# A change to a kernel

A Trainium2 kernel in raw Bass. Each change is traced through the code before it is run; then its result is given, and at the end why.

## The inputs

From the reference program:

~~~python
D_MODEL = 1024
BATCH = 1
SEQ = 256
DEPTH = 2
CHUNK = 64
Q_BLOCK = 128
ROPE_THETA = 500000.0
NORM_EPS = 1e-6
NEG_INF = -1e30
N_EVEN = (DEPTH + 1) // 2
N_ODD = DEPTH // 2
H_A = 8
Q_LORA = 256
KV_LORA = 128
NOPE_A = 64
ROPE_A = 32
V_A = 64
H_B = 8
DH_B = 64
ROT_B = DH_B // 4
H_IDX = 8
D_IDX = 32
ROT_IDX = D_IDX // 4
TOPK_MAX = 256
EVEN_SPLIT_SIZES = (Q_LORA, KV_LORA, ROPE_A, H_B * DH_B, H_B * DH_B, H_B * DH_B, H_IDX * D_IDX, D_IDX, H_IDX)
IN_EVEN = sum(EVEN_SPLIT_SIZES)
MIX_EVEN = H_A * V_A + H_B * DH_B
H_C = 8
DH_C = 64
ROT_C = DH_C // 4
IN_ODD = 3 * H_C * 2 * DH_C
MIX_ODD = H_C * 2 * DH_C
D_FF = 2816
N_EXP = 8
TOP_E = 2
D_FF_E = 3584
kernel_name = 'hybrid_mla_dsa_diffattn_moe_streaming'
_drawn_inputs = setup_inputs
def setup_inputs(seed: int = 0) -> dict:
    key = jax.random.key(seed)
    keys = jax.random.split(key, 32)
    kl = [keys[i] for i in range(32)]
    f32 = jnp.float32
    def w(i, shape, fan_in):
        return jax.random.normal(kl[i], shape, f32) * fan_in ** -0.5
    def gain(i, shape):
        return 1.0 + 0.02 * jax.random.normal(kl[i], shape, f32)
    E, O = N_EVEN, N_ODD
    return {
        'x': jax.random.normal(kl[0], (BATCH, SEQ, D_MODEL), f32),
        'ev_norm_mix': gain(1, (E, D_MODEL)),
        'ev_w_in': w(2, (E, D_MODEL, IN_EVEN), D_MODEL),
        'ev_g_q_lat': gain(3, (E, Q_LORA)),
        'ev_w_uq': w(4, (E, Q_LORA, H_A * (NOPE_A + ROPE_A)), Q_LORA),
        'ev_g_kv_lat': gain(5, (E, KV_LORA)),
        'ev_w_ukv': w(6, (E, KV_LORA, H_A * (NOPE_A + V_A)), KV_LORA),
        'ev_g_idx_k': gain(7, (E, D_IDX)),
        'ev_w_out': w(8, (E, MIX_EVEN, D_MODEL), MIX_EVEN),
        'ev_norm_ffn': gain(9, (E, D_MODEL)),
        'ev_w_gate': w(10, (E, D_MODEL, D_FF), D_MODEL),
        'ev_w_up': w(11, (E, D_MODEL, D_FF), D_MODEL),
        'ev_w_down': w(12, (E, D_FF, D_MODEL), D_FF),
        'od_norm_mix': gain(13, (O, D_MODEL)),
        'od_w_qkv': w(14, (O, D_MODEL, IN_ODD), D_MODEL),
        'od_lambda_q1': 0.1 * jax.random.normal(kl[15], (O, DH_C), f32),
        'od_lambda_k1': 0.1 * jax.random.normal(kl[16], (O, DH_C), f32),
        'od_lambda_q2': 0.1 * jax.random.normal(kl[17], (O, DH_C), f32),
        'od_lambda_k2': 0.1 * jax.random.normal(kl[18], (O, DH_C), f32),
        'od_g_sub': gain(19, (O, 2 * DH_C)),
        'od_w_out': w(20, (O, MIX_ODD, D_MODEL), MIX_ODD),
        'od_norm_ffn': gain(21, (O, D_MODEL)),
        'od_w_router': w(22, (O, D_MODEL, N_EXP), D_MODEL),
        'od_w_gate_e': w(23, (O, N_EXP, D_MODEL, D_FF_E), D_MODEL),
        'od_w_up_e': w(24, (O, N_EXP, D_MODEL, D_FF_E), D_MODEL),
        'od_w_down_e': w(25, (O, N_EXP, D_FF_E, D_MODEL), D_FF_E),
        'final_norm': gain(26, (D_MODEL,)),
    }
def setup_inputs(seed=0):
    import zlib
    import numpy as np
    out = dict(_drawn_inputs(seed))
    spreads = {}
    factors = {'ev_g_q_lat': 3.838,
     'od_norm_mix': 2.691,
     'final_norm': 22.131,
     'od_lambda_k1': 3.233,
     'od_lambda_k2': 5.143,
     'od_g_sub': 3.308,
     'od_norm_ffn': 3.071}
    for name, (base, spread) in spreads.items():
        noise = np.random.default_rng([zlib.crc32(name.encode()), seed]).standard_normal(out[name].shape)
        drawn = base * np.exp(spread * noise) if base else spread * noise
        out[name] = __import__('jax').numpy.asarray(drawn.astype(out[name].dtype))
    for name, factor in factors.items():
        out[name] = (out[name] * factor).astype(out[name].dtype)
    return out
~~~

## The kernel

This version passes the check below. Parts that the changes do not touch are left out, as marked.

~~~python
import math
from contextlib import ExitStack
import concourse.bass as bass
from concourse import mybir
ALU = mybir.AluOpType
ACT = mybir.ActivationFunctionType
AX = mybir.AxisListType
F32 = mybir.dt.float32
F32R = mybir.dt.float32r
I32 = mybir.dt.int32
U32 = mybir.dt.uint32
P = 128
S, D = 256, 1024
T = S // P
KC = D // P
# ... lines 16 to 20 left out
NOPE, ROPE_A, V_A = 64, 32, 64
DH = 64
Q_LORA, KV_LORA = 256, 128
D_IDX = 32
D_FF, D_FF_E, N_EXP = 2816, 3584, 8
IN_EVEN = 2248
C_Q, C_KV, K_ROPE, Q_B, K_B, V_B, Q_I, K_I, W_I = 0, 256, 384, 416, 928, 1440, 1952, 2208, 2240
# ... lines 28 to 32 left out
RAW, HL = 7, 3
TW = 2048
# ... lines 35 to 37 left out
FFN_STEPS = 6
T_QKV = T_FFN + 33
T_OUT1 = T_QKV + 12
T_MOE = T_OUT1 + 4
RING = 14
WIDTHS = [1024, 1024, 1024, 512]
E_STEPS = len(WIDTHS)
ORDER = [("gate", 0), ("up", 0), ("gate", 1), ("up", 1), ("down", 0), ("gate", 2), ("up", 2), ("down", 1),
# ... lines 46 to 51 stand in the diff
EMPTY = COLS * CAP
LAST = N_EXP - 1
# ... lines 54 to 58 left out
K_ID, K_IOTA, K_TRI, K_HID, K_E, N_CONST = 0, 128, 256, 384, 768, 776
# ... lines 60 to 70 left out
    tiles, i = {}, 0
    for kind, s in ORDER:
        n = 4 if WIDTHS[s] == 1024 else 2
        tiles[kind, s] = list(range(i, i + n))
# ... lines 75 to 77 left out
TILES = job_tiles()
def ring_slot(i):
    return (T_MOE + i) % RAW if i % RING < RAW else i % RING
def trunk(nc, a):
    x_in, consts_in, rope_in, out = a["x"], a["consts"], a["rope"], a["out"]
    with ExitStack() as ctx:
        base = 16512
        limit = 229368
        def at(name, offset, shape, dt=F32):
            return nc.alloc_sbuf_tensor_at(name, shape, dt, offset=offset).ap()
        top = [base]
        def sb(name, shape, dt=F32):
            size = 4
            for n in shape[1:]:
                size *= n
            o = top[0]
            top[0] = (o + size + 31) // 32 * 32
            assert top[0] <= limit, (name, top[0])
            return at(name, o, shape, dt), o
        def sem(name):
            return ctx.enter_context(nc.semaphore(name))
        raw, raw_at = sb("raw", [P, RAW, TW])
        w_hi, _ = sb("w_hi", [P, HL, TW], F32R)
        w_lo, _ = sb("w_lo", [P, HL, TW], F32R)
        xt_lo, xt_lo_at = sb("xt_lo", [P, KC, S], F32R)
        xt_hi, xt_at = sb("xt_hi", [P, KC, S], F32R)
        x, _ = sb("x_sb", [P, T, D])
# ... lines 105 to 107 left out
        qa, qa_at = sb("qa", [P, T, H, NOPE + ROPE_A])
# ... lines 109 to 112 left out
        pr, pr_at = sb("pr", [P, 3, 512])
        pt, _ = sb("pt", [P, 2, 2, P])
        cst, _ = sb("cst", [P, N_CONST])
        rope, _ = sb("rope_sb", [P, T, N_ROT])
        key_mask, _ = sb("key_mask", [P, T, S])
        gains, _ = sb("gains", [P, N_GAINS])
        stat, _ = sb("stat", [P, 96])
        sums, _ = sb("sums", [P, 64])
        peak, _ = sb("peak", [P, 4, 2])
# ... lines 122 to 127 stand in the diff
        xn = at("xn", z_at + 16384, [P, T, D])
        sg = at("sg", z_at, [P, T, 512])
        hh = at("hh", z_at + 4096, [P, T, 512])
        lat_hi = at("lat_hi", qk_at, [P, 3, S], F32R)
# ... lines 132 to 145 left out
        xg = at("xg", xt_at, [P, KC, CAP])
        xg_tok = at("xg_tok", xt_at + 4096, [CAP, D])
        m_sg = at("m_sg", z_at, [P, 768])
        m_hh = at("m_hh", z_at + 4096, [P, 768])
# ... lines 150 to 164 stand in the diff
        wr_2 = at("wr_2", pr_at + 4352, [P, KC, 2 * N_EXP], F32R)
        final_gain = at("final_gain", pr_at, [P, D])
        g_idx = at("g_idx", pr_at + 4096, [P, D_IDX])
        lam_in = at("lam_in", pr_at + 4096 + 128, [P, 4, DH])
# ... lines 169 to 173 left out
        iota_e = cst[:, K_E:K_E + 8]
        ones, _ = sb("ones", [P, P])
        ones_r, _ = sb("ones_r", [P, P], F32R)
        tri_r, _ = sb("tri_r", [P, P], F32R)
        iota_1, _ = sb("iota_1", [P, P])
        chose_r, _ = sb("chose_r", [P, T, 8], F32R)
        hidden = [cst[:, K_HID:K_HID + P], cst[:, K_HID + P:K_HID + P + S]]
        B = [nc.alloc_psum_tensor(f"bank{i}", [P, 512], F32).ap() for i in range(8)]
# ... lines 182 to 193 left out
        tile_used = sem("tile_used")
# ... lines 195 to 243 left out
        logits_copied = sem("logits_copied")
        logits_turned = sem("logits_turned")
# ... lines 246 to 251 stand in the diff
        chosen = sem("chosen")
        gap_ready = sem("gap_ready")
# ... lines 254 to 258 left out
        y_out = sem("y_out")
        y_tail_out = sem("y_tail_out")
        y_part_done = sem("y_part_done")
        y_stored = sem("y_stored")
# ... lines 263 to 265 left out
        routed = sem("routed")
        gate_done = sem("gate_done")
        up_done = sem("up_done")
        down_done = sem("down_done")
        m_silu = sem("m_silu")
        m_h = sem("m_h")
        m_t = sem("m_t")
        m_turned = sem("m_turned")
# ... lines 274 to 276 left out
        xg_ready = sem("xg_ready")
        sel_turned = sem("sel_turned")
        sel_t_ready = sem("sel_t_ready")
        y_hi_ready = sem("y_hi_ready")
        y_lo_ready = sem("y_lo_ready")
        scattered = sem("scattered")
        added = sem("added")
# ... lines 284 to 292 left out
        done = sem("done")
# ... lines 294 to 313 left out
            def down(n):
                return [(4, 512, fd.rearrange("(c p) f -> p c f", p=P)[:, 4 * n:4 * n + 4, 512 * hf:512 * hf + 512])
                        for hf in range(2)]
# ... lines 317 to 342 left out
        def _(sp):
# ... lines 344 to 358 left out
            def load(j, e, first=False, last=False):
                gate_w = a["od_w_gate_e"][0, bass.ds(e, 1)].rearrange("o (c p) f -> p (o c) f", p=P)
                up_w = a["od_w_up_e"][0, bass.ds(e, 1)].rearrange("o (c p) f -> p (o c) f", p=P)
                down_w = a["od_w_down_e"][0, bass.ds(e, 1)].rearrange("o (c p) f -> p (o c) f", p=P)
                for kind, s in ORDER:
                    for k, i in enumerate(TILES[kind, s]):
                        if kind == "down":
                            src = down_w[:, 8 * s + 2 * k:8 * s + 2 * k + 2, :]
                        else:
                            n = TW // WIDTHS[s]
                            src = (gate_w if kind == "gate" else up_w)[:, n * k:n * k + n, 1024 * s:1024 * s + WIDTHS[s]]
                        if i == NEXT_X and not last:
                            sp.wait_ge(rows_sent, 16 * 2 * T)
                            sp.wait_ge(gathered, j * 2 + 2)
                            sp.dma_start(xg_tok, slot_rows[bass.ds((j + 1) * CAP, CAP)]).then_inc(x_rows_landed, 16)
                        slot_i = ring_slot(i)
                        if not first or i >= RING:
                            sp.wait_ge(tile_used, j * JOB + T_MOE + i - RING + 1)
                        elif i < RAW:
                            sp.wait_ge(lo_ready, T_MOE + i - RAW + 1)
                        elif i < RAW + 2 * HL:
                            sp.wait_ge(tile_used, T_MOE)
                        else:
                            sp.wait_ge(logits, 1)
# ... lines 383 to 397 stand in the diff
            sp.wait_ge(stored, 16 * T)
        def small(c, n=16):
            return moe_s[:, c:c + n]
        def pair(c):
            return small(c).rearrange("p (b e) -> p b e", b=T)
        lg, top, gap, pick = pair(0), pair(16), small(32, 2), small(40, 4).rearrange("p (b k) -> p b k", b=T)
        pick_0, tmp, spot = pair(48), pair(64), pair(96)
        picks = small(48, 32).rearrange("p (k b e) -> p b k e", k=2, b=T)
# ... lines 406 to 411 stand in the diff
        def _(act):
            act.dma_start(gain_rows[G_MIX0:G_MIX0 + 8, :], a["ev_norm_mix"][0].rearrange("(c p) -> c p", p=P)).then_inc(mix_landed, 16)
            def hi_part(i, size=None):
                size = size_of[i] if size is None else size
                act.wait_ge(raw_landed[i % RAW], 16 * (i // RAW + 1))
                if i >= HL:
                    act.wait_ge(tile_used, i - HL + 1)
                act.activation(w_hi[:, i % HL, 0:size], raw[:, i % RAW, 0:size], ACT.Copy).then_inc(hi_ready, 1)
            def hi_piece(i, c):
                n = size_of[i] // 4
                if c == 0:
                    act.wait_ge(raw_landed[i % RAW], 16 * (i // RAW + 1))
                    act.wait_ge(tile_used, i - HL + 1)
                part = act.activation(w_hi[:, i % HL, n * c:n * c + n], raw[:, i % RAW, n * c:n * c + n], ACT.Copy)
                if c == 3:
                    part.then_inc(hi_ready, 1)
# ... lines 428 to 730 left out
            for k, (bank, c0, n) in enumerate(FIRST_ROWS):
                act.wait_ge(first_gathered, k + 1)
                one = act.activation(xg[:, c0:c0 + n, :], B[bank][:, 0:n * CAP].rearrange("p (c t) -> p c t", c=n), ACT.Copy)
                if c0 == 0 or c0 + n == KC:
                    one.then_inc(xg_ready, 1)
            def take_next(j):
                for k in range(2):
# ... lines 738 to 765 stand in the diff
                        act.wait_ge(gap_ready, 1)
# ... lines 767 to 797 stand in the diff
                if half:
# ... lines 799 to 804 left out
            for b in range(T):
                act.wait_ge(half_gained, b + 1)
                act.activation(x[:, b, 0:512], gained[:, b], ACT.Copy, scale=stat[:, LAST_MS + b:LAST_MS + b + 1])\
                   .then_inc(done_1 if b else done, 1)
        @block.gpsimd
        def _(pool):
            pool.memset(ones[:, :], 1.0).then_inc(ones_set, 1)
# ... lines 812 to 818 left out
            pool.dma_start(g_idx, a["ev_g_idx_k"].to_broadcast([P, D_IDX])).then_inc(small_landed, 16)
# ... lines 820 to 859 left out
            pool.dma_start(gain_row, a["od_norm_ffn"].to_broadcast([P, D])).then_inc(gain_row_landed, 16)
# ... lines 861 to 868 left out
            def link(ins):
                roped[0] += 1
# ... lines 871 to 884 stand in the diff
                ins = pool.tensor_tensor(picked[:, k], one, row_of, ALU.mult)
            link(ins)
            for w in (4, 2, 1):
                link(pool.tensor_tensor(picked[:, :, :, 0:w], picked[:, :, :, 0:w], picked[:, :, :, w:2 * w], ALU.add))
            pool.tensor_copy(rows[:, 0:2 * T].rearrange("p (b k) -> p k b", b=T), picked[:, :, :, 0]).then_inc(rows_known, 1)
# ... lines 890 to 895 left out
            pool.tensor_copy(over[:, 1:MAX_OVER + 2], number[:, 0:MAX_OVER + 1]).then_inc(overs_listed, 1)
# ... lines 897 to 911 left out
        def _(dve):
            steps = [0]
            def link(ins):
                steps[0] += 1
                ins.then_inc(v_step, 1)
                dve.wait_ge(v_step, steps[0])
# ... lines 918 to 1368 left out
            for b in range(T):
                one = dve.max_index(top_i[:, b], top[:, b], lg[:, b])
# ... lines 1371 to 1374 left out
            dve.tensor_tensor(chose_r[:, :, :], pick_0, tmp, ALU.add).then_inc(chosen, 1)
# ... lines 1376 to 1384 left out
            dve.wait_ge(iota_ready, 1)
            dve.wait_ge(places, 1)
# ... lines 1387 to 1404 stand in the diff
                for b in range(T):
                    for k, one in enumerate((pick_0, tmp)):
                        link(dve.tensor_tensor_reduce(picked[:, 0, b], one[:, b], row_of[:, b], 1.0, 0.0, ALU.mult, ALU.add,
# ... lines 1408 to 1446 stand in the diff
                    one.then_inc(m_h, 1)
                    if last:
                        if s == 0:
                            rows_to_add()
                            select_last()
                        elif s == 1:
                            gates()
# ... lines 1454 to 1471 stand in the diff
                part = x[:, b, 512 * half:512 * half + 512]
# ... lines 1473 to 1482 stand in the diff
            dve.wait_ge(squares, counts["squares"])
            mean = stat[:, LAST_MS:LAST_MS + 2]
            dve.scalar_tensor_tensor(mean, mean, EPS, stat[:, LAST_MS + 2:LAST_MS + 4], ALU.add, ALU.add).then_inc(var_ready, 1)
# ... lines 1486 to 1490 left out
            dve.scalar_tensor_tensor(x[:, 0, 512:], x[:, 0, 512:], stat[:, LAST_MS:LAST_MS + 1], final_gain[:, 512:], ALU.mult, ALU.mult)\
               .then_inc(done, 1)
# ... lines 1493 to 1495 left out
        def _(pe):
            def three(out_ap, l_hi, l_lo, r_hi, r_lo, first, last):
                pe.matmul(out_ap, l_hi, r_hi, start=first, stop=False)
                pe.matmul(out_ap, l_hi, r_lo, start=False, stop=False)
                return pe.matmul(out_ap, l_lo, r_hi, start=False, stop=last)
# ... lines 1501 to 2016 left out
            def turn_next(j):
                pe.wait_ge(x_rows_landed, j * 16 + 16)
                for half in range(2):
                    for c in range(4 * half, 4 * half + 4):
                        m = pe.transpose(B[1 + 2 * half][:, (c % 4) * CAP:(c % 4 + 1) * CAP], xg_tok[:, c * P:c * P + P], ident[0:CAP, 0:CAP])
                    m.then_inc(gathered, 1)
# ... lines 2023 to 2029 stand in the diff
            for bank, c0, n in FIRST_ROWS:
# ... lines 2031 to 2037 stand in the diff
                                 tile_position=(0, 32 * g))
            def landed(j, i):
                before = sum(t % RAW == ring_slot(i) for t in range(T_MOE))
                pe.wait_ge(ring_landed[ring_slot(i)], j * (16 * JOB // RING) + 16 * (before + i // RING + 1))
            def weights(i, chunks):
                return ring[:, ring_slot(i)].rearrange("p (c f) -> p c f", c=chunks)
            def wide(j, kind, s):
                base, done = (0, gate_done) if kind == "gate" else (2, up_done)
                chunks, n = TW // WIDTHS[s], WIDTHS[s] // 4
                tiles = TILES[kind, s]
                touched = set()
                def chunk(kc):
                    if kind == "gate" and s == 0 and kc % 4 == 0 and kc not in touched:
                        pe.wait_ge(xg_ready, 2 * j + kc // 4 + 1)
# ... lines 2052 to 2057 left out
                def three(bank, kc, lo, hi):
                    w = chunk(kc)
                    return [strip(g, bank, 0, xg[:, kc, 32 * g:32 * g + 32], w[:, lo:hi], kc == 0, kc == KC - 1) for g in range(3)]
# ... lines 2061 to 2065 left out
                if s < 3:
# ... lines 2067 to 2070 left out
                    if kind == "up" and s:
                        pe.wait_ge(m_turned, j * E_STEPS + s)
                    for c in range(KC):
                        ends = three(base + 1, c, 2 * n, 3 * n) + [fourth(2, c)]
                        if c % chunks == chunks - 1:
                            ends.pop().then_inc(tile_used, 1)
                else:
                    for c in range(KC):
                        ends = three(base, c, 0, 3 * n)
                        for q, kc in order[3 * c:3 * c + 3]:
                            m = fourth(q, kc)
                            if q == 2 and kc % chunks == chunks - 1:
# ... lines 2083 to 2088 stand in the diff
                return m_ht[:, s % 2, at:at + 32]
            def down(j, s, chunk_range):
                def three(bank, c, w, lo, hi):
                    return [strip(g, bank, 0, h_slice(s, c, g), w[:, lo:hi], s == 0 and c == 0, s == E_STEPS - 1 and c == 3)
                            for g in range(3)]
                def fourth(q, c, w):
                    return strip(3, 4 + q, 0, h_slice(s, c, q), w[:, 768:], s == 0 and c == 0, s == E_STEPS - 1 and c == 3)
                for c in chunk_range:
                    i = TILES["down", s][c // 2]
                    if c % 2 == 0:
                        landed(j, i)
                    w = weights(i, 2)[:, c % 2]
                    fourth(0, c, w)
                    three(4, c, w, 0, 512)
                    fourth(1, c, w)
                    three(5, c, w, 512, 768)
# ... lines 2105 to 2111 stand in the diff
                def three(bank, c, lo, hi):
                    w = weights(tiles[c // 2], 2)[:, c % 2]
                    return [strip(g, bank, 0, h_slice(s, c, g), w[:, lo:hi], False, c == 3) for g in range(3)]
                def fourth(q, c):
                    w = weights(tiles[c // 2], 2)[:, c % 2]
# ... lines 2117 to 2149 stand in the diff
                            pe.wait_ge(y_out, j * 2 + 2)
                            pe.wait_ge(y_tail_out, j * 3 + 3)
                        down(j, s - 1, range(KC))
# ... lines 2153 to 2188 stand in the diff
    return 4 + b if half else ((3, 1), (1, 3))[layer][b]
def out_bank(layer, b, q):
# ... lines 2191 to 2232 left out
~~~

## The check

Each version is built for the chip and then run in the instruction-level simulator with its race detector on. The run must end, and the outputs must be finite and agree with the reference within bounds. A version can fail by a data race, a semaphore race, a deadlock, NaN or inf, wrong values, a read of memory that it has not written, or a refusal by the build. The simulator fills memory that was never written with NaN and refuses most reads of bytes that still belong to an earlier tile. The race detector takes semaphore waits and drains, with what follows from them, as order. Queue order serves between TensorE's matmuls and transposes, except in the row-tile case below; on another engine it does not order a compute instruction's write after an earlier compute instruction's read, whatever the distance. It also counts as data races, when nothing orders them, two engines on one PSUM bank and 32-partition quadrant, reads included; two matmuls from different row tiles of one tiling mode into one bank and quadrant; and two Pool instructions in which different Q7 cores both read or both write the same 16 partitions, the cores being counted from each operand's start partition. A wait on an engine's compute instruction covers its earlier compute instructions. Most reads of SBUF or PSUM bytes last written under another tensor's name are refused, padding included.

## Change 1, to the kernel above

~~~diff
--- before.py
+++ after.py
@@ -46,6 +46,8 @@
          ("gate", 3), ("up", 3), ("down", 2), ("down", 3)]
 JOB = 42
 CAP = 96
+HALF = 64
+SMALL_JOBS = (1, N_EXP - 1)
 MAX_OVER = 5
 COLS = N_EXP + MAX_OVER
 SLOTS = COLS * CAP + 1
@@ -122,6 +124,7 @@
         recip, _ = sb("recip", [P, 8])
         top8, _ = sb("top8", [P, 8])
         over, _ = sb("over", [P, MAX_OVER + 2], I32)
+        expert_of, _ = sb("expert_of", [P, N_EXP], I32)
         rows, _ = sb("rows", [P, 4 * T], U32)
         slot_rows = nc.dram_tensor("slot_rows", [SLOTS, D], F32, kind="Internal").ap()
         ix_b1 = [at("ix_b1_0", ka_at, [P, 512]), at("ix_b1_1", ka_at + 4096, [P, 512])]
@@ -150,15 +153,16 @@
         m_ht = at("m_ht", z_at + 8192, [P, 2, 768])
         zeros = at("zeros", qa_at, [P, D])
         gain_row = at("gain_row", idx_at, [P, D])
-        y_hi = at("y_hi", qa_at, [CAP, 512], F32R)
-        y_lo = at("y_lo", qa_at + 4096, [CAP, 512], F32R)
-        sel = at("sel", qa_at + 8192, [P, T, CAP], F32R)
-        sel_t = at("sel_t", qa_at + 9216, [CAP, S], F32R)
+        y_hi = at("y_hi", qa_at, [P, 256], F32R)
+        y_lo = at("y_lo", qa_at + 4096, [P, 256], F32R)
+        y_second = at("y_second", qa_at + 6144, [P, 256])
+        sel = at("sel", qa_at + 8192, [P, T, P], F32R)
+        sel_t = at("sel_t", qa_at + 9216, [P, S], F32R)
         ident_r = at("ident_r", qa_at + 10240, [P, P], F32R)
         y = at("y", qa_at, [CAP, D])
         y_got = at("y_got", qk_at, [P, 2 * T, D])
         gained = at("gained", z_at + 16384, [P, T, 512])
-        moe_s = at("moe_s", pr_at + 4928, [P, 240])
+        moe_s = at("moe_s", pr_at + 4928, [P, 300])
         top_i = at("top_i", pr_at + 4864, [P, T, 8], U32)
         over_s = at("over_s", sc_at + 1024, [P, 144])
         wr = at("wr", pr_at + 4096, [P, KC, N_EXP])
@@ -246,6 +250,7 @@
         wr_gained = sem("wr_gained")
         spots_ready = sem("spots_ready")
         overs_listed = sem("overs_listed")
+        jobs_ordered = sem("jobs_ordered")
         wr_split = sem("wr_split")
         wr_split_lo = sem("wr_split_lo")
         logits = sem("logits")
@@ -383,15 +388,16 @@
                         sp.dma_start(ring[:, slot_i].rearrange("p (c f) -> p c f", f=src.shape[-1]), src)\
                             .then_inc(ring_landed[slot_i], 16)
             load(0, 0, first=True)
+            sp.wait_ge(jobs_ordered, 1)
             with sp.Fori(1, LAST) as j:
-                load(j, j)
+                load(j, sp.value_load(expert_of[0:1, bass.ds(j, 1)], min_val=0, max_val=N_EXP - 1))
             sp.wait_ge(routed, 1)
             sp.wait_ge(overs_listed, 1)
             n_over = sp.value_load(over[0:1, 0:1], min_val=0, max_val=MAX_OVER)
             with sp.If(n_over > 0):
                 with sp.Fori(0, n_over) as i:
                     load(i + LAST, sp.value_load(over[0:1, bass.ds(i + 1, 1)], min_val=0, max_val=N_EXP - 1))
-            load(n_over + LAST, LAST, last=True)
+            load(n_over + LAST, sp.value_load(expert_of[0:1, LAST:N_EXP], min_val=0, max_val=N_EXP - 1), last=True)
             for b in range(T):
                 sp.wait_ge(done_1 if b else done, 2)
                 sp.dma_start(out[0].rearrange("(b p) d -> b p d", p=P)[b], x[:, b]).then_inc(stored, 16)
@@ -406,6 +412,9 @@
         ov, cum, rank, number = (small(c, 8) for c in (120, 128, 136, 168))
         row_of, row_at = pair(200), small(216, 2 * T)
         first_row, moved = small(144, 8), small(152, 8)
+        key, cut, job_of, is_last = (small(c, 8) for c in (240, 248, 256, 264))
+        pair_s = pair(272)
+        less = over_s[:, 80:144].rearrange("p (a b) -> p a b", a=8)
         before = over_s[:, 0:8 * (MAX_OVER + 1)].rearrange("p (o e) -> p o e", e=8)
         picked = over_s[:, 48:80].rearrange("p (k b e) -> p k b e", k=2, b=T)
         @block.scalar
@@ -738,28 +747,28 @@
                     act.wait_ge(gathered, j * 2 + 2 + k + 1)
                     act.activation(xg[:, 4 * k:4 * k + 4, :], B[1 + 2 * k][:, 0:4 * CAP].rearrange("p (c t) -> p c t", c=4), ACT.Copy)\
                        .then_inc(xg_ready, 1)
-            def gate_out(j, s):
+            def gate_out(j, s, half):
                 act.wait_ge(gate_done, 3 * (j * E_STEPS + s + 1))
                 act.wait_ge(tile_used, j * JOB + T_MOE + TILES["gate", s][-1] + 1)
                 if s:
                     act.wait_ge(m_h, j * E_STEPS + s)
-                n = 3 * WIDTHS[s] // 4
+                n = part_width(s, half)
                 one = act.activation(m_sg[:, 0:min(n, 512)], B[0][:, 0:min(n, 512)], ACT.Silu)
                 if n > 512:
                     one = act.activation(m_sg[:, 512:n], B[1][:, 0:n - 512], ACT.Silu)
                 one.then_inc(m_silu, 1)
-            def turned_out(j, s):
+            def turned_out(j, s, half):
                 act.wait_ge(m_t, j * E_STEPS + s + 1)
-                n = 3 * WIDTHS[s] // 4
+                n = part_width(s, half)
                 one = act.activation(m_ht[:, s % 2, 0:min(n, 512)], B[7][:, 0:min(n, 512)], ACT.Copy)
                 if n > 512:
                     one = act.activation(m_ht[:, s % 2, 512:n], B[3][:, 0:n - 512], ACT.Copy)
                 one.then_inc(m_turned, 1)
-            def job(j, last=False):
+            def job(j, half=False, last=False):
                 for s in range(E_STEPS):
-                    gate_out(j, s)
+                    gate_out(j, s, half)
                     if s:
-                        turned_out(j, s - 1)
+                        turned_out(j, s - 1, half)
                     if last and s == 0:
                         act.wait_ge(y_stored, j * 16 + 16)
                         act.activation(stat[:, 92:93], ones[:, 0:1], ACT.Copy).then_inc(rows_all_stored, 1)
@@ -767,31 +776,39 @@
                         act.activation(moe_s[:, 32:34], moe_s[:, 32:34], ACT.Exp).then_inc(gate_exp, 1)
                     if last and s == 3:
                         act.wait_ge(sel_turned, 1)
-                        act.activation(sel_t[:, :], B[1][0:CAP, 0:S], ACT.Copy).then_inc(sel_t_ready, 1)
-                turned_out(j, E_STEPS - 1)
+                        act.activation(sel_t[:, :], B[1][:, 0:S], ACT.Copy).then_inc(sel_t_ready, 1)
+                turned_out(j, E_STEPS - 1, half)
                 if not last:
                     take_next(j)
-            def leave(j):
+            def leave(j, half=False):
+                n = HALF if half else CAP
                 act.wait_ge(y_stored, j * 16 + 16)
                 act.wait_ge(down_done, 3 * (j + 1))
                 act.wait_ge(tile_used, j * JOB + T_MOE + JOB)
-                act.activation(y[:, 0:512], B[4][0:CAP, :], ACT.Copy).then_inc(y_out, 1)
-                act.activation(y[:, 512:768], B[5][0:CAP, 0:256], ACT.Copy).then_inc(y_out, 1)
+                if half:
+                    act.activation(y[0:HALF, 0:512], B[4][0:HALF, :], ACT.Copy).then_inc(y_out, 2)
+                else:
+                    act.activation(y[:, 0:512], B[4][0:CAP, :], ACT.Copy).then_inc(y_out, 1)
+                    act.activation(y[:, 512:768], B[5][0:CAP, 0:256], ACT.Copy).then_inc(y_out, 1)
                 act.wait_ge(y_out, j * 2 + 4)
                 act.wait_ge(y_tail_out, j * 3 + 6)
-                act.dma_start(slot_rows[bass.ds(j * CAP, CAP)], y).then_inc(y_stored, 16)
+                act.dma_start(slot_rows[bass.ds(j * CAP, n)], y[0:n]).then_inc(y_stored, 16)
+            for j in range(LAST - 1):
+                job(j, half=j in SMALL_JOBS)
+                leave(j, half=j in SMALL_JOBS)
             act.wait_ge(routed, 1)
             n_over = act.value_load(over[0:1, 0:1], min_val=0, max_val=MAX_OVER)
-            with act.Fori(0, n_over + LAST) as j:
+            with act.Fori(LAST - 1, n_over + LAST) as j:
                 job(j)
                 leave(j)
             end = n_over + LAST
-            job(end, last=True)
+            job(end, half=True, last=True)
             act.activation(stat[:, 93:94], ones[:, 0:1], ACT.Sqrt)
-            act.wait_ge(y_part_done, 3)
-            act.activation(y_hi[:, :], B[4][0:CAP, :], ACT.Copy).then_inc(y_hi_ready, 1)
+            act.wait_ge(y_part_done, 4)
+            act.activation(y_hi[:, :], B[4][:, 0:256], ACT.Copy).then_inc(y_hi_ready, 1)
             act.wait_ge(down_done, 3 * (end + 1))
-            act.activation(y[:, 512:768], B[5][0:CAP, 0:256], ACT.Copy).then_inc(y_hi_ready, 1)
+            act.wait_ge(tile_used, end * JOB + T_MOE + JOB)
+            act.activation(y_second[:, :], B[5][:, 0:256], ACT.Copy).then_inc(y_hi_ready, 1)
             for k in range(4):
                 b, half = k % 2, k // 2
                 act.wait_ge(added, k + 1)
@@ -871,14 +888,17 @@
                 ins.then_inc(p_step, 1)
                 pool.wait_ge(p_step, roped[0])
             pool.wait_ge(spots_ready, 1)
-            link(pool.tensor_scalar(first_row, iota_e, float(CAP), -1.0, ALU.mult, ALU.add))
+            pool.tensor_scalar(first_row, job_of, float(CAP), -1.0, ALU.mult, ALU.add)
             link(pool.tensor_scalar(number[:, 7:8], cum[:, 7:8], float(CAP), None, ALU.mult))
-            link(pool.tensor_tensor(first_row[:, LAST:N_EXP], number[:, 7:8], first_row[:, LAST:N_EXP], ALU.add))
+            link(pool.tensor_tensor(number, number[:, 7:8].to_broadcast([P, N_EXP]), is_last, ALU.mult))
+            link(pool.tensor_tensor(first_row, number, first_row, ALU.add))
             pool.tensor_tensor(row_of, spot, first_row.unsqueeze(1).to_broadcast([P, T, N_EXP]), ALU.add)
+            pool.tensor_tensor(picked[:, 0], spot, cut.unsqueeze(1).to_broadcast([P, T, N_EXP]), ALU.add)
             link(pool.tensor_tensor(rank, cum, ov, ALU.subtract))
             link(pool.tensor_scalar(moved, rank, float(CAP), float((LAST - 1) * CAP - 1), ALU.mult, ALU.add))
             link(pool.tensor_tensor(moved, moved, first_row, ALU.subtract))
-            link(pool.tensor_scalar(picked[:, 0], spot, float(CAP), None, ALU.is_gt))
+            link(pool.tensor_tensor(moved, moved, cut, ALU.add))
+            link(pool.tensor_scalar(picked[:, 0], picked[:, 0], float(CAP), None, ALU.is_gt))
             link(pool.tensor_tensor(picked[:, 0], picked[:, 0], moved.unsqueeze(1).to_broadcast([P, T, N_EXP]), ALU.mult))
             link(pool.tensor_tensor(row_of, row_of, picked[:, 0], ALU.add))
             for k, one in enumerate((pick_0, tmp)):
@@ -1387,18 +1407,29 @@
             for b in range(T):
                 link(dve.scalar_tensor_tensor(spot[:, b, 0:1], B[6 + b][:, 0:1], 1.0, chose[:, b, 0:1], ALU.add, ALU.mult))
             for b in range(T):
-                one = dve.tensor_scalar(sel[:, b, :], iota_1[:, 0:CAP], spot[:, b, 0:1], None, ALU.is_equal)
+                one = dve.tensor_scalar(sel[:, b, 0:CAP], iota_1[:, 0:CAP], spot[:, b, 0:1], None, ALU.is_equal)
             one.then_inc(sel_ready, 1)
             dve.wait_ge(counted, 1)
-            link(dve.tensor_scalar(ov, B[5][:, 0:8], float(CAP), None, ALU.is_gt))
-            link(dve.scalar_tensor_tensor(ov, B[5][:, 0:8], float(2 * CAP), ov, ALU.is_gt, ALU.add))
+            dve.tensor_scalar(key[:, 0:1], ones[:, 0:1], float(N_EXP * 2 * S), None, ALU.mult)
+            link(dve.scalar_tensor_tensor(key[:, 1:8], B[5][:, 1:8], float(N_EXP), iota_e[:, 1:8], ALU.mult, ALU.add))
+            link(dve.tensor_tensor(less, key.unsqueeze(1).to_broadcast([P, 8, 8]), key.unsqueeze(2).to_broadcast([P, 8, 8]), ALU.is_lt))
+            link(dve.tensor_reduce(rank, less, AX.X, ALU.add))
+            dve.tensor_scalar(is_last, rank, 0.0, None, ALU.is_equal)
+            link(dve.tensor_scalar(cut, rank, 2.0, float(CAP - HALF), ALU.is_lt, ALU.mult))
+            dve.tensor_scalar(job_of[:, 0:1], ones[:, 0:1], 0.0, None, ALU.mult)
+            dve.scalar_tensor_tensor(job_of[:, 1:8], is_last[:, 1:8], float(LAST), rank[:, 1:8], ALU.mult, ALU.add)
+            link(dve.tensor_tensor(key, B[5][:, 0:8], cut, ALU.add))
+            link(dve.tensor_scalar(ov, key, float(CAP), None, ALU.is_gt))
+            link(dve.scalar_tensor_tensor(ov, key, float(2 * CAP), ov, ALU.is_gt, ALU.add))
             link(dve.tensor_tensor_scan(cum, ones[:, 0:8], ov, 0.0, ALU.mult, ALU.add))
             dve.tensor_copy(over[:, 0:1], cum[:, 7:8]).then_inc(routed, 1)
             for b in range(T):
                 one = dve.scalar_tensor_tensor(spot[:, b], B[6 + b][:, 0:8], 1.0, chose[:, b], ALU.add, ALU.mult)
             one.then_inc(spots_ready, 1)
-            dve.wait_ge(routed, 1)
-            n_over = dve.value_load(over[0:1, 0:1], min_val=0, max_val=MAX_OVER)
+            link(dve.tensor_tensor(less, job_of.unsqueeze(1).to_broadcast([P, 8, 8]), iota_e.unsqueeze(2).to_broadcast([P, 8, 8]), ALU.is_equal))
+            link(dve.tensor_tensor(less, less, iota_e.unsqueeze(1).to_broadcast([P, 8, 8]), ALU.mult))
+            link(dve.tensor_reduce(key, less, AX.X, ALU.add))
+            dve.tensor_copy(expert_of[:, :], key).then_inc(jobs_ordered, 1)
             dve.wait_ge(first_gathered, len(FIRST_ROWS))
             dve.engine_nop().then_inc(gathered, 2)
             def pick_rows():
@@ -1408,39 +1439,45 @@
                                                       row_at[:, 2 * b + k:2 * b + k + 1]))
             def rows_to_add():
                 dve.wait_ge(rows_known, 1)
-                spot_7, row_7 = spot[:, :, LAST], row_of[:, :, LAST]
-                absent = small(112, 2)
-                link(dve.tensor_scalar(absent, row_7, -1.0, float(EMPTY), ALU.mult, ALU.add))
-                link(dve.scalar_tensor_tensor(absent, spot_7, float(CAP), absent, ALU.is_le, ALU.mult))
-                link(dve.tensor_tensor(row_7, row_7, absent, ALU.add))
+                last_8 = is_last.unsqueeze(1).to_broadcast([P, T, N_EXP])
+                link(dve.tensor_scalar(pair_s, row_of, -1.0, float(EMPTY), ALU.mult, ALU.add))
+                link(dve.scalar_tensor_tensor(pair_s, spot, float(HALF), pair_s, ALU.is_le, ALU.mult))
+                link(dve.tensor_tensor(pair_s, pair_s, last_8, ALU.mult))
+                link(dve.tensor_tensor(row_of, row_of, pair_s, ALU.add))
+                link(dve.tensor_tensor(pair_s, spot, last_8, ALU.mult))
+                link(dve.tensor_reduce(spot_last, pair_s, AX.X, ALU.add))
                 pick_rows()
                 dve.tensor_copy(rows[:, 2 * T:4 * T], row_at).then_inc(y_rows_known, 1)
-            gate_0, gate_1, gate_7, part_7 = (small(c, 2) for c in (36, 38, 44, 46))
+            gate_0, gate_1, gate_7, part_7, spot_last = (small(c, 2) for c in (36, 38, 44, 46, 112))
             def gates():
                 dve.wait_ge(gate_exp, 1)
                 link(dve.tensor_scalar(small(34, 2), gap, 1.0, None, ALU.add))
                 link(dve.reciprocal(gate_0, small(34, 2)))
                 link(dve.tensor_tensor(gate_1, gate_0, gap, ALU.mult))
-                dve.tensor_tensor(gate_7, gate_0, pick_0[:, :, LAST], ALU.mult)
-                link(dve.tensor_tensor(part_7, gate_1, tmp[:, :, LAST], ALU.mult))
+                last_8 = is_last.unsqueeze(1).to_broadcast([P, T, N_EXP])
+                for one, gate, part in ((pick_0, gate_0, gate_7), (tmp, gate_1, part_7)):
+                    link(dve.tensor_tensor(pair_s, one, last_8, ALU.mult))
+                    link(dve.tensor_reduce(part, pair_s, AX.X, ALU.add))
+                    link(dve.tensor_tensor(part, part, gate, ALU.mult))
                 link(dve.tensor_tensor(gate_7, gate_7, part_7, ALU.add))
             def select_last():
                 for b in range(T):
-                    one = dve.tensor_scalar(sel[:, b, :], iota_1[:, 0:CAP], spot[:, b, LAST:N_EXP], None, ALU.is_equal)
+                    for k in range(2):
+                        one = dve.tensor_scalar(sel[:, b, HALF * k:HALF * k + HALF], iota_1[:, 0:HALF], spot_last[:, b:b + 1], None, ALU.is_equal)
                 one.then_inc(sel_ready, 1)
             def add_rows(b, k):
                 dve.wait_ge(y_got_landed, 16 * 2 * T)
                 link(dve.scalar_tensor_tensor(x[:, b], y_got[:, 2 * b + k], small(36 + 2 * k + b, 1), x[:, b], ALU.mult, ALU.add))
             def tail_out(q):
                 return dve.tensor_copy(y[32 * q:32 * q + 32, 768:], B[4 + q][96:P, 0:256])
-            def job(j, last=False):
+            def job(j, half=False, last=False):
                 for s in range(E_STEPS):
                     dve.wait_ge(up_done, 3 * (j * E_STEPS + s + 1))
                     dve.wait_ge(tile_used, j * JOB + T_MOE + TILES["up", s][-1] + 1)
                     dve.wait_ge(m_silu, j * E_STEPS + s + 1)
                     if s:
                         dve.wait_ge(m_t, j * E_STEPS + s)
-                    n = 3 * WIDTHS[s] // 4
+                    n = part_width(s, half)
                     one = dve.tensor_tensor(m_hh[:, 0:min(n, 512)], m_sg[:, 0:min(n, 512)], B[2][:, 0:min(n, 512)], ALU.mult)
                     if n > 512:
                         one = dve.tensor_tensor(m_hh[:, 512:n], m_sg[:, 512:n], B[3][:, 0:n - 512], ALU.mult)
@@ -1454,18 +1491,27 @@
                         elif s == 2:
                             for k in range(2 * T):
                                 add_rows(*divmod(k, 2))
-            def leave(j):
+            def leave(j, half=False):
                 dve.wait_ge(y_stored, j * 16 + 16)
                 dve.wait_ge(tile_used, j * JOB + T_MOE + JOB)
-                for q in range(3):
-                    tail_out(q).then_inc(y_tail_out, 1)
+                if half:
+                    dve.wait_ge(down_done, 3 * (j + 1))
+                    dve.tensor_copy(y[0:HALF, 512:], B[4][HALF:P, :]).then_inc(y_tail_out, 3)
+                else:
+                    for q in range(3):
+                        tail_out(q).then_inc(y_tail_out, 1)
             dve.engine_nop().then_inc(y_out, 2)
             dve.engine_nop().then_inc(y_tail_out, 3)
             dve.engine_nop().then_inc(y_stored, 16)
-            with dve.Fori(0, n_over + LAST) as j:
+            for j in range(LAST - 1):
+                job(j, half=j in SMALL_JOBS)
+                leave(j, half=j in SMALL_JOBS)
+            dve.wait_ge(routed, 1)
+            n_over = dve.value_load(over[0:1, 0:1], min_val=0, max_val=MAX_OVER)
+            with dve.Fori(LAST - 1, n_over + LAST) as j:
                 job(j)
                 leave(j)
-            job(n_over + LAST, last=True)
+            job(n_over + LAST, half=True, last=True)
             dve.wait_ge(late_landed, 32)
             def add_scattered(k):
                 b, half = k % 2, k // 2
@@ -1473,10 +1519,7 @@
                 dve.wait_ge(scattered, k + 1)
                 dve.scalar_tensor_tensor(part, B[SCATTER_BANKS[k]][:, :], gate_7[:, b:b + 1], part, ALU.mult, ALU.add).then_inc(added, 1)
             dve.wait_ge(y_hi_ready, 1)
-            dve.tensor_tensor(y_lo[:, :], B[4][0:CAP, :], y_hi[:, :].bitcast(F32), ALU.subtract).then_inc(y_lo_ready, 1)
-            dve.wait_ge(tile_used, (n_over + LAST) * JOB + T_MOE + JOB)
-            for q in range(3):
-                tail_out(q).then_inc(y_tail_out, 1)
+            dve.tensor_tensor(y_lo[:, :], B[4][:, 0:256], y_hi[:, :].bitcast(F32), ALU.subtract).then_inc(y_lo_ready, 1)
             for k in range(4):
                 add_scattered(k)
             counts["squares"] += 4
@@ -2023,7 +2066,7 @@
             def turn_sel():
                 pe.wait_ge(sel_ready, 2)
                 for b in range(T):
-                    m = pe.matmul(B[1][0:CAP, b * P:b * P + P], sel[:, b, :], ident_r[:, :], start=True, stop=True)
+                    m = pe.matmul(B[1][:, b * P:b * P + P], sel[:, b, :], ident_r[:, :], start=True, stop=True)
                 m.then_inc(sel_turned, 1)
             pe.wait_ge(sel_ready, 1)
             pe.wait_ge(rows_scaled, T)
@@ -2031,7 +2074,7 @@
                 for c in range(c0, c0 + n):
                     for b in range(T):
                         m = pe.matmul(B[bank][:, (c - c0) * CAP:(c - c0) * CAP + CAP], xn[:, b, c * P:c * P + P],
-                                      sel[:, b, :].bitcast(F32), start=(b == 0), stop=(b == 1))
+                                      sel[:, b, 0:CAP].bitcast(F32), start=(b == 0), stop=(b == 1))
                 m.then_inc(first_gathered, 1)
             def strip(g, bank, c0, tokens, w, first, last):
                 return pe.matmul(B[bank][32 * g:32 * g + 32, c0:c0 + w.shape[-1]], tokens, w, start=first, stop=last,
@@ -2083,6 +2126,62 @@
                                 m.then_inc(tile_used, 1)
                 for m in ends:
                     m.then_inc(done, 1)
+            def wide_half(j, kind, s):
+                bank, done = (0, gate_done) if kind == "gate" else (2, up_done)
+                chunks, n = TW // WIDTHS[s], WIDTHS[s] // 2
+                for c in range(KC):
+                    if kind == "gate" and s == 0 and c % 4 == 0:
+                        pe.wait_ge(xg_ready, 2 * j + c // 4 + 1)
+                    i = TILES[kind, s][c // chunks]
+                    if c % chunks == 0:
+                        landed(j, i)
+                    w = weights(i, chunks)[:, c % chunks]
+                    ends = [strip(g, bank, 0, xg[:, c, 32 * (g % 2):32 * (g % 2) + 32], w[:, n * (g // 2):n * (g // 2) + n],
+                                  c == 0, c == KC - 1) for g in range(4)]
+                    if c % chunks == chunks - 1:
+                        ends.pop().then_inc(tile_used, 1)
+                for m in ends:
+                    m.then_inc(done, 1)
+            def h_half(s, c, g):
+                full = WIDTHS[s] // 256
+                at = c % full * P + HALF * (c // full) + 32 * g
+                return m_ht[:, s % 2, at:at + 32]
+            def down_half(j, s, chunk_range):
+                for c in chunk_range:
+                    i = TILES["down", s][c // 2]
+                    if c % 2 == 0:
+                        landed(j, i)
+                    w = weights(i, 2)[:, c % 2]
+                    end = s == E_STEPS - 1 and c == 3
+                    ends = [strip(g, 4, 0, h_half(s, c, g % 2), w[:, 512 * (g // 2):512 * (g // 2) + 512], s == 0 and c == 0, end)
+                            for g in range(4)]
+                    if c % 2:
+                        ends.pop().then_inc(tile_used, 1)
+                if end:
+                    for m in ends:
+                        m.then_inc(down_done, 1)
+            def down_parts(j, s, chunk_range):
+                def part(k, c):
+                    w = weights(TILES["down", s][c // 2], 2)[:, c % 2]
+                    return [strip(g, 4 + k, 0, h_half(s, c, g % 2), w[:, 512 * k + 256 * (g // 2):512 * k + 256 * (g // 2) + 256],
+                                  s == 0 and c == 0, s == E_STEPS - 1 and c == 3) for g in range(4)]
+                for c in chunk_range:
+                    if c % 2 == 0:
+                        landed(j, TILES["down", s][c // 2])
+                    ends = part(0, c)
+                    if s < E_STEPS - 1:
+                        ends = part(1, c)
+                        if c % 2:
+                            ends.pop().then_inc(tile_used, 1)
+                if s == E_STEPS - 1:
+                    for m in ends:
+                        m.then_inc(y_part_done, 1)
+                    for c in chunk_range:
+                        ends = part(1, c)
+                        if c % 2:
+                            ends.pop().then_inc(tile_used, 1)
+                    for m in ends:
+                        m.then_inc(down_done, 1)
             def h_slice(s, c, g):
                 full = 3 * WIDTHS[s] // 512
                 at = (c * P + 32 * g) if c < full else ((full // 3 * g + c - full) * P + 96)
@@ -2105,7 +2204,7 @@
                     m = fourth(2, c, w)
                     if c % 2:
                         m.then_inc(tile_used, 1)
-            def down_last(j, last):
+            def down_last(j):
                 s, tiles = E_STEPS - 1, TILES["down", E_STEPS - 1]
                 for i in tiles:
                     landed(j, i)
@@ -2117,33 +2216,28 @@
                     return strip(3, 4 + q, 0, h_slice(s, c, q), w[:, 768:], False, c == 3)
                 for c in range(4):
                     fourth(0, c)
-                    ends = three(4, c, 0, 512)
+                    three(4, c, 0, 512)
                     fourth(1, c)
-                if last:
-                    for m in ends:
-                        m.then_inc(y_part_done, 1)
                 for c in range(4):
                     ends = three(5, c, 512, 768) + [fourth(2, c)]
                     if c % 2:
                         ends.pop().then_inc(tile_used, 1)
                 for m in ends:
                     m.then_inc(down_done, 1)
-            def turn_h(j, s):
+            def turn_h(j, s, half=False):
                 pe.wait_ge(m_h, j * E_STEPS + s + 1)
                 if s:
                     pe.wait_ge(m_turned, j * E_STEPS + s)
-                for c in range(3 * WIDTHS[s] // 512):
+                for c in range(part_width(s, half) // P):
                     m = pe.transpose(B[7 if c < 4 else 3][:, c % 4 * P:c % 4 * P + P], m_hh[:, c * P:c * P + P], ident)
                 m.then_inc(m_t, 1)
-            def job(j, last=False):
+            def job(j):
                 for s in range(E_STEPS):
                     if s:
                         pe.wait_ge(m_silu, j * E_STEPS + s)
                     wide(j, "gate", s)
                     if s:
                         turn_h(j, s - 1)
-                    if s == 3 and last:
-                        turn_sel()
                     wide(j, "up", s)
                     if s in (1, 2):
                         if s == 1:
@@ -2153,36 +2247,64 @@
                 pe.wait_ge(m_turned, j * E_STEPS + 3)
                 down(j, 2, range(2))
                 turn_h(j, 3)
+                turn_next(j)
+                down(j, 2, range(2, KC))
+                pe.wait_ge(m_turned, j * E_STEPS + 4)
+                down_last(j)
+            def half_job(j, last=False):
+                down_of = down_parts if last else down_half
+                for s in range(E_STEPS):
+                    if s:
+                        pe.wait_ge(m_silu, j * E_STEPS + s)
+                    wide_half(j, "gate", s)
+                    if s:
+                        turn_h(j, s - 1, half=True)
+                    if s == 3 and last:
+                        turn_sel()
+                    wide_half(j, "up", s)
+                    if s in (1, 2):
+                        pe.wait_ge(m_turned, j * E_STEPS + s)
+                        if s == 1:
+                            pe.wait_ge(y_out, j * 2 + 2)
+                            pe.wait_ge(y_tail_out, j * 3 + 3)
+                        down_of(j, s - 1, range(KC))
+                pe.wait_ge(m_turned, j * E_STEPS + 3)
+                down_of(j, 2, range(2))
+                turn_h(j, 3, half=True)
                 if not last:
                     turn_next(j)
-                down(j, 2, range(2, KC))
+                down_of(j, 2, range(2, KC))
                 pe.wait_ge(m_turned, j * E_STEPS + 4)
-                down_last(j, last)
+                down_of(j, 3, range(4))
+            for j in range(LAST - 1):
+                (half_job if j in SMALL_JOBS else job)(j)
             pe.wait_ge(routed, 1)
             n_over = pe.value_load(over[0:1, 0:1], min_val=0, max_val=MAX_OVER)
-            for j in range(LAST - 1):
-                job(j)
             with pe.Fori(LAST - 1, n_over + LAST) as j:
                 job(j)
-            job(n_over + LAST, last=True)
+            half_job(n_over + LAST, last=True)
             pe.wait_ge(sel_t_ready, 1)
             for k in range(4):
                 b, half = k % 2, k // 2
-                dst, to_b = B[SCATTER_BANKS[k]][:, :], sel_t[:, b * P:b * P + P]
-                if half == 0:
+                pe.wait_ge(y_hi_ready, half + 1)
+                if not half:
                     pe.wait_ge(y_lo_ready, 1)
-                    pe.matmul(dst, to_b, y_hi[:, :], start=True, stop=False)
-                    m = pe.matmul(dst, to_b, y_lo[:, :], start=False, stop=True)
-                else:
-                    pe.wait_ge(y_hi_ready, 2)
-                    pe.wait_ge(y_tail_out, 3 * (n_over + LAST) + 6)
-                    m = pe.matmul(dst, to_b.bitcast(F32), y[:, 512:], start=True, stop=True)
+                for r in range(2):
+                    rows_r = slice(HALF * r, HALF * r + HALF)
+                    dst, to_b = B[SCATTER_BANKS[k]][:, 256 * r:256 * r + 256], sel_t[rows_r, b * P:b * P + P]
+                    if half == 0:
+                        pe.matmul(dst, to_b, y_hi[rows_r, :], start=True, stop=False)
+                        m = pe.matmul(dst, to_b, y_lo[rows_r, :], start=False, stop=True)
+                    else:
+                        m = pe.matmul(dst, to_b.bitcast(F32), y_second[rows_r, :], start=True, stop=True)
                 m.then_inc(scattered, 1)
     return nc
 SCATTER_BANKS = [0, 1, 2, 3]
 FIRST_ROWS = [(1, 0, 4), (3, 4, 2), (2, 6, 2)]
 def turn_bank(g):
     return 4 + g % 4 if g < 10 else 2 + g % 2 if g < 14 else g - 10 if g < 18 else 4 + g % 2
+def part_width(s, half):
+    return WIDTHS[s] // 2 if half else 3 * WIDTHS[s] // 4
 def block_bank(b, k):
     return (6, 4)[b] + k
 def o_bank(layer, half, b):
~~~

### Trace

1. Hunks in order.
- Constants `HALF = 64`, `SMALL_JOBS = (1, 7)`; new `expert_of` [P, 8] I32; semaphore `jobs_ordered`.
- `y_hi`, `y_lo` become [P, 256]; new `y_second` at `qa_at + 6144`; `sel` [P, T, P]; `sel_t` [P, S]; `moe_s` 300 columns.
- SP loads the expert index from `expert_of`.
- New slices `key, cut, job_of, is_last, pair_s`, and `less` in `over_s`.
- ACT: half variants of `gate_out`, `turned_out`, `leave`; jobs 0 to 5 unrolled; copies from B[1], B[4], B[5].
- Pool: `first_row`, `moved`, `picked` use `job_of`, `is_last`, `cut`.
- DVE: ranking, `rows_to_add`, `gates`, `select_last`, `leave`; final `tail_out` block removed.
- PE: `turn_sel`, `wide_half`, `down_half`, `down_parts`, `half_job`; the scatter split over `r` in 0..1 into B[0..3].

2. Layout. `y_second` takes bytes 6144..7168 from `qa_at`, after `y_lo` (4096..5120). `sel` is 2·128·4 = 1024 bytes, 8192..9216; `sel_t` 9216..10240, up to `ident_r`. `y` covers 0..4096, so `y_second` lies outside it. `moe_s` ends at 4928 + 1200 = 6128 inside `pr` (6144). `pair_s` is columns 272..288, `less` columns 80..144 of `over_s`. All fit.

3. DVE ranking. Are the unlinked writes ordered before their readers? `key[:, 0:1]` is followed by a linked write, whose wait covers it. `is_last` is covered by the link on `cut`; both `job_of` writes by the link on `key = B[5] + cut`. That write of `key` follows the linked `less` read. Values: `key[0]` = 4096 exceeds 8·256 + 7, so expert 0 has rank 7, rank 0 gets job 7, ranks 1..6 get jobs 1..6. `cut` = 32 for ranks 0 and 1, matching jobs 7 and 1. The second `key` reduce comes after linked reads by `ov`. `expert_of` is written before `jobs_ordered`, and SP waits for 1 before its `value_load`; jobs 1 onward on PE need those loads, and DVE raises it before its job loop, so no cycle forms.

4. Pool. `spots_ready` is raised after `job_of`, `cut`, `is_last`, `cum`. Does the Pool write of `rank` race the DVE reads of it? The last DVE read is the `job_of[:, 1:8]` line, earlier than the `spots_ready` increment, which covers it. The unlinked `first_row` write is covered by the link on `number[:, 7:8]`. The unlinked `picked[:, 0]` write is covered by the link on `rank`. An overflowing token gets `spot + cut + rank·96 + 6·96 − 1`; at spot 65, cut 32, rank 0 this is row 672 = 7·96, the first row of job 7. `pool.tensor_tensor(number, number[:, 7:8].to_broadcast(...), is_last, ...)` reads an element it also writes within one instruction; whether column 7 is read before its write depends on element order, and column 7 is the last written. The writer of `number` for `over[:, 1:]` lies in left-out lines 890 to 895.

5. Counts for half job j = 1. `wide_half` pops one of four ends per tile onto `tile_used`; at c = 7 three remain, so `gate_done` and `up_done` gain 3 per step, as `3 * (j * E_STEPS + s + 1)` needs. `down_half` ends with c = 3, `end` true, three increments of `down_done`. Tiles: 4+4+4+2 for each of gate, up, down = 42 = `JOB`. ACT `leave` waits `y_out >= 6`: start 2, job 0 adds 2, the half copy adds 2. DVE adds 3 to `y_tail_out`: 3 + 3 + 3 = 9 = 1·3 + 6. Both match. ACT reads B[4] partitions 0..63, DVE 64..127: different quadrants.

6. Bank 3 in a half job. `wide_half` "up" writes B[2] only, n ≤ 512, and `turn_h` has at most 4 chunks, all B[7]. The `m_turned` wait that `wide` has before "up" and `wide_half` leaves out guarded B[3]; `half_job` places it before `down_of` for s = 1, 2. `turn_h(j, s)` waits `m_turned >= 4j + s` before rewriting B[7]. Does "up" step s overwrite B[2] before DVE has read step s − 1? `turn_h(j, s − 1)` waits `m_h` first. For s = 0, the previous job's `turn_h(j, 3)` did.

7. Last job. `down_parts` at s = 3 gives four increments of `y_part_done`; ACT waits for 4. Then part 1 writes B[5] while ACT reads B[4]. ACT waits `down_done` and `tile_used` before B[5]. DVE reads B[4] after `y_hi_ready >= 1`. `y_hi` overlaps `y`; the ACT wait `y_stored >= j*16 + 16` at s = 0 covers the last store. `turn_sel` writes B[1] after `sel_ready >= 2`; all 128 columns of `sel` are written by `select_last`. The removed DVE block took its `tile_used` wait and three `y_tail_out` increments; the PE wait on them is gone too.

8. Half store. `y[0:64]` goes to rows 96..159 of `slot_rows`; rows 160..191 keep inputs and no token points at them, since spots above 64 move away. `xg_tok` still loads 96 rows; what fills unsent rows lies in left-out lines.

9. The scatter. For k = 0: r = 0 has `to_b = sel_t[0:64, 0:128]`, `y_hi[0:64]`, `dst = B[0][:, 0:256]`. r = 1 has `sel_t[64:128, 0:128]`, `y_hi[64:128]`, `dst = B[0][:, 256:512]`. The Trainium skill, page TensorE: Matmul & The Clock Gate, says the row position of the tile follows the start partition of the operands. So r = 0 runs in the row tile at 0 and r = 1 in the row tile at 64, both with K = 64 and M = 128, one tiling mode. Both write B[0] on all four quadrants. Is anything between them? The waits `y_hi_ready`, `y_lo_ready` stand before `for r in range(2):`; the only increment, `m.then_inc(scattered, 1)`, follows the loop. No wait or drain separates the `y_lo[0:64]` matmul from the `y_hi[64:128]` matmul. The Trainium skill, page PSUM — Partial Sum Buffer, states that different row tiles may not use one bank at the same time, disjoint columns included, and software must order them. Queue order does not serve across row tiles in this check, so the pair is unordered on every schedule. The same holds for k = 1, 2, 3.

10. Values of the scatter. The r = 1 `start=True` clears bits only after the r = 0 group is issued in full, and data stays. Columns 0..255 and 256..511 of each half match `down_parts`, where g = 2, 3 take offset 256.

11. Weighing. Apart from the left-out lines named in steps 4 and 8, steps 2 to 8 close on printed waits and counts; the self-overlapping Pool broadcast of step 4 is a possible earlier trouble only. Step 9 is certain: two matmuls from row tiles 0 and 64 into B[0], same quadrants, with no semaphore between them. The run is expected to stop there with a data race at the first scatter block.

Verdict before the run: it fails with a data race (chance of passing: 10 in 100).

### Result

The version failed with a data race.

~~~text
PsumBankConflict: PSUM bank conflict (core 0): PE WRITE(bank0) and the earlier PE WRITE(bank0) both use PSUM bank 0, partitions 0-31, and nothing orders them: the earlier instruction is PE instruction #7872 and engine PE is only synchronized with PE instructions through #7854. PSUM collision: two Tensor Engine matmuls from different row tiles (stationary operands at SBUF partitions 0 and 64, tiling mode 64x128) write the same PSUM bank quadrant (partitions 0-127 and 0-127) without ordering. The PE array runs different row tiles of one tiling mode concurrently; on trn2 this is NRT error 1004 (PSUM_COLLISION) at 4 or more fp32 columns per matmul and silently wrong sums at 1-2 columns.
Prior Instruction I-13075 :  PE Matmult out=[dt.float32@bank0_set:[[512, 128], [1, 256]]] in=[dt.float32r@y_lo_106_set:[[256, 64], [1, 256]], dt.float32r@sel_t_109_set:[[256, 64], [1, 128]]] start_tensor_calc=False stop_tensor_calc=True tile_size=(64, 128) tile_position=(0, 0) 
Current Instruction I-13076 :  PE Matmult out=[dt.float32@bank0_set+256:[[512, 128], [1, 256]]] in=[dt.float32r@y_hi_105_set+16384:[[256, 64], [1, 256]], dt.float32r@sel_t_109_set+16384:[[256, 64], [1, 128]]] start_tensor_calc=True stop_tensor_calc=False tile_size=(64, 128) tile_position=(64, 0) 
~~~

## Trying a fix

Step 9 found this fault. PE instruction #7872, the `y_lo` matmul at `tile_position=(0, 0)`, and I-13076, the `y_hi` matmul at (64, 0), both write bank0. A repair must make PE wait for the `r = 0` group before the `r = 1` group, for every `k`.

~~~diff
--- before.py
+++ after.py
@@ -286,4 +286,5 @@
         y_lo_ready = sem("y_lo_ready")
         scattered = sem("scattered")
+        half_scattered = sem("half_scattered")
         added = sem("added")
         late_landed = sem("late_landed")
@@ -2298,4 +2299,7 @@
                     else:
                         m = pe.matmul(dst, to_b.bitcast(F32), y_second[rows_r, :], start=True, stop=True)
+                    if r == 0:
+                        m.then_inc(half_scattered, 1)
+                        pe.wait_ge(half_scattered, k + 1)
                 m.then_inc(scattered, 1)
     return nc
~~~

The last matmul of each `r = 0` group raises `half_scattered`, and PE waits for `k + 1` before the row tile at 64 writes that bank. The next increment follows that wait, so the count cannot race. `scattered` keeps one increment per `k`, so the DVE wait stands. Consecutive `k` use different banks. The remaining risk is in the tail never yet reached: the values from the half layout, the ranking, or a later race. Chance of passing: 80 in 100.

The patched version passed the check.

The patched version passes, so the run confirms the wait between the two row tiles, though it was not run on a chip. The patch cures the fault and keeps the half layout. It gives up the overlap of the `r = 0` and `r = 1` groups. The cause's "must make PE wait" is too strong: a separate bank for each row tile, with VectorE reading both, would also remove the conflict.

## Why change 1 failed

The Trainium skill, page PSUM — Partial Sum Buffer, gives the rule: different row tiles may not write one bank and quadrant at once, and software must order them. Before the change these matmuls read `sel_t[:, ...]` whole from partition 0, in one row tile, so queue order served. On a chip the skill page reports error 1004 at 4 or more fp32 columns; these write 256 (not run on a chip).

The trace in hindsight. Step 9 decided it and named the exact pair of the message. Steps 4 and 8 rested on left-out lines (the writer of `number` for `over[:, 1:]`, the fill of unsent rows) and said so. The self-overlapping Pool broadcast of step 4 did not stop the run, and the patched version keeps it unchanged; that settles it for the simulator only. The row counts and semaphore counts of steps 4 to 7 also stand unchanged in the patched version.

To carry over. When a change makes matmuls read operand slices that start at different partitions (0 and 64 here), check the PSUM bank and quadrants that each one writes. Different row tiles of one tiling mode that share a bank and quadrant need a semaphore wait or a drain between them, even for disjoint columns; otherwise give them different banks or different quadrants.
